# A change to a kernel

A Trainium2 kernel in raw Bass. Each change is traced through the code before it is run; then its result is given, and at the end why.

## The inputs

From the reference program:

~~~python
D_MODEL = 1024
BATCH = 1
SEQ = 512
DEPTH = 2
CHUNK = 64
Q_BLOCK = 128
EPS = 1e-6
ROPE_THETA = 10000.0
CONV_DIM = D_MODEL
CONV_W = 3
SSD_HEADS = 16
SSD_HEAD_DIM = 64
SSD_DIM = SSD_HEADS * SSD_HEAD_DIM
SSD_GROUPS = 2
SSD_STATE = 64
SSD_CONV_W = 4
SSD_CONV_DIM = SSD_DIM + 2 * SSD_GROUPS * SSD_STATE
IN_EVEN = 3 * CONV_DIM + SSD_DIM + SSD_CONV_DIM + SSD_HEADS
MIX_EVEN = CONV_DIM + SSD_DIM
DIFF_HEADS = 8
DIFF_HEAD_DIM = 64
D_FF = 2816
N_EXPERTS = 8
TOP_K = 2
MOE_BLOCK = 128
N_EVEN = (DEPTH + 1) // 2
N_ODD = DEPTH // 2
kernel_name = "hybrid_conv_ssd_diffattn_moe_trunk"
~~~

The reference program's inputs, by name, type and shape:

~~~text
x: float32 [1, 512, 1024]
even_norm_mix: float32 [1, 1024]
even_w_in: float32 [1, 1024, 5392]
even_conv_w: float32 [1, 3, 1024]
ssd_conv_w: float32 [1, 4, 1280]
ssd_conv_b: float32 [1, 1280]
ssd_dt_bias: float32 [1, 16]
ssd_a_log: float32 [1, 16]
ssd_d: float32 [1, 16]
ssd_norm_g: float32 [1, 1024]
even_w_out: float32 [1, 2048, 1024]
even_norm_ffn: float32 [1, 1024]
ffn_w_gate: float32 [1, 1024, 2816]
ffn_w_up: float32 [1, 1024, 2816]
ffn_w_down: float32 [1, 2816, 1024]
odd_norm_mix: float32 [1, 1024]
attn_w_qkv: float32 [1, 1024, 3072]
attn_q_norm: float32 [1, 64]
attn_k_norm: float32 [1, 64]
attn_lambda_q1: float32 [1, 64]
attn_lambda_k1: float32 [1, 64]
attn_lambda_q2: float32 [1, 64]
attn_lambda_k2: float32 [1, 64]
attn_sub_norm: float32 [1, 128]
attn_w_o: float32 [1, 1024, 1024]
odd_norm_ffn: float32 [1, 1024]
moe_w_router: float32 [1, 1024, 8]
moe_w_gate: float32 [1, 8, 1024, 2816]
moe_w_up: float32 [1, 8, 1024, 2816]
moe_w_down: float32 [1, 8, 2816, 1024]
~~~

## The kernel

This version passes the check below. Parts that the changes do not touch are left out, as marked.

~~~python
import math
import numpy as np
import concourse.bass as bass
from concourse import mybir
F32 = mybir.dt.float32
F32R = mybir.dt.float32r
BF16 = mybir.dt.bfloat16
I32 = mybir.dt.int32
U32 = mybir.dt.uint32
ALU = mybir.AluOpType
ACT = mybir.ActivationFunctionType
AX = mybir.AxisListType
P = 128
D = 1024
SEQ = 512
NT = SEQ // P
KD = D // P
# ... lines 18 to 22 left out
SSD_HEADS, SSD_HD, SSD_N = 16, 64, 64
GROUP_HEADS = SSD_HEADS // 2
XBC_TILES = (D + 4 * SSD_N) // P
COL_CG, COL_HV, COL_Z, COL_XBC = D, 2 * D, 3 * D, 4 * D
COL_END = 4 * D + XBC_TILES * P + SSD_HEADS
# ... lines 28 to 59 left out
U_DT = U_XBC + XBC_TILES
# ... lines 61 to 72 left out
R_CONV, R_SCONV, R_SBIAS = 0, 3 * KD, 3 * KD + 4 * XBC_TILES
R_GAIN = R_SBIAS + XBC_TILES
R_FIRST = R_GAIN + KD
N_COLS = R_FIRST + KD
def build_trunk(nc, t, h_slots):
    base = (nc.sbuf_base + LINE - 1) // LINE * LINE
    top = nc.sbuf_usable_end
    def place(name, shape, dtype, offset):
        n = int(np.prod(shape[1:])) * 4
        assert base + offset + n <= top, (name, base + offset + n - top)
        return nc.alloc_sbuf_tensor_at(name, shape, dtype, offset=base + offset), offset + n
    x_sb, o = place("x_sb", [P, NT, D], F32, 0)
    act_a_hi, o = place("act_a_hi", [P, KD, SEQ], F32R, o)
    act_a_lo, o_b = place("act_a_lo", [P, KD, SEQ], F32R, o)
    act_b_hi, o = place("act_b_hi", [P, KD, SEQ], F32R, o_b)
    act_b_lo, o = place("act_b_lo", [P, KD, SEQ], F32R, o)
    raw, o = place("raw", [P, RAW_SLOTS, UNIT], F32, o)
    w_hi, o = place("w_hi", [P, HL_SLOTS, UNIT], F32R, o)
    w_lo, o = place("w_lo", [P, HL_SLOTS, UNIT], F32R, o)
    gain, o = place("gain", [P, D], F32, o)
    htmp, o = place("htmp", [P, D], F32, o)
    ident, o = place("ident", [P, P], F32, o)
    t_incl, o = place("t_incl", [P, P], F32, o)
    t_gt, o = place("t_gt", [P, P], F32, o)
    ones, o = place("ones", [P, P], F32, o)
    cols, o = place("cols", [P, 96], F32, o)
    small, o = place("small", [P, 64], F32, o)
    stat, o = place("stat", [P, 64], F32, o)
    scratch = (o + LINE - 1) // LINE * LINE
    xbcT, o = place("xbcT", [P, XBC_TILES, SEQ], F32, scratch)
    zs, o = place("zs", [P, NT, D], F32, o)
    xs, o = place("xs", [P, D], F32, o)
    b_tok, o = place("b_tok", [P, P], F32, o)
    xdt, o = place("xdt", [P, D], F32, o)
    xw, o = place("xw", [P, D], F32, o)
    spans, o = place("spans", [P, 2, 4, P], F32R, o)
# ... lines 109 to 120 stand in the diff
    dt_rows, o2 = place("dt_rows", [P, SEQ], F32, o2)
    root_diag, o2 = place("root_diag", [P, NT, P], F32, o2)
    assert o2 <= o_xs + 4 * D * 4 + P * 4
    x_feat, _ = place("x_feat", [P, KD, SEQ], F32, scratch + XBC_TILES * SEQ * 4)
    root_sb, root_sq = gain[:, 0:SEQ], gain[:, SEQ:2 * SEQ]
    y_gain, _ = place("y_gain", [P, D], F32, scratch)
    htmp3, o2 = place("htmp3", [P, D], F32, scratch + 65536 - D * 4)
    normed = {2: (htmp, htmp3), 3: (htmp, htmp3)}
    ff_hi, o = place("ff_hi", [P, HALF_FT, SEQ], F32R, scratch)
    ff_lo, o = place("ff_lo", [P, HALF_FT, SEQ], F32R, o)
    ff_gate, o = place("ff_gate", [P, 2, SEQ], F32, o)
    ff_val, o = place("ff_val", [P, 2, SEQ], F32, o)
    q_tok, o = place("q_tok", [P, NT, D], F32, scratch)
    k_tok, o = place("k_tok", [P, NT, D], F32, o)
    v_tok, o = place("v_tok", [P, NT, D], F32, o)
    trig, o = place("trig", [P, NT, 2, 32], F32, o)
    rot_c, o = place("rot_c", [P, 2, NT, HD], F32, o)
    rot_s, o = place("rot_s", [P, 2, NT, HD], F32, o)
    att_small, o = place("att_small", [P, 8 * HD], F32, o)
    head_ss, o = place("head_ss", [P, 64], F32, o)
    rot_tmp, rot_sum = htmp[:, 0:SEQ], htmp[:, SEQ:2 * SEQ]
    sq_tmp, _ = place("sq_tmp", [P, SEQ], F32, scratch + 65536 - 4096)
    qT, o = place("qT", [P, KD, SEQ], F32, o_b)
    kT, o = place("kT", [P, KD, SEQ], F32, o)
    probs, o = place("probs", [P, 2, 2, SEQ], F32, scratch)
    diff, o = place("diff", [P, 2, SEQ], F32, o)
    diffT, o = place("diffT", [P, 2, SEQ], F32, o)
    soft, o = place("soft", [P, 4, 8], F32, scratch + 65536)
    mask, _ = place("mask", [P, P + 64], BF16, o)
    o_tok, o = place("o_tok", [P, NT, D], F32, scratch + NT * D * 4)
    h_tok, _ = place("h_tok", [P, NT, ROW], F32, 5 * NT * D * 4 - NT * INFO * 4)
    hT, _ = place("hT", [P, KD, SEQ], F32, 3 * NT * D * 4)
    sq_dump, _ = place("sq_dump", [P, D], F32, scratch)
    ps = nc.alloc_psum_tensor("ps", [P, 8, 512], F32)
    def tile_of(n, j):
        return NT - 1 - j if n == 4 else j
    def flat(ap):
        return ap.bitcast(F32)
    sems = {}
    def sem(name):
        sems[name] = nc.alloc_semaphore(name)
        return sems[name]
    unit_in = [sem(f"unit_in{i}") for i in range(RAW_SLOTS)]
    hi_done, lo_done, unit_used = sem("hi_done"), sem("lo_done"), sem("unit_used")
    x_in = [sem(f"x_in{i}") for i in range(NT)]
    cols_in, small_in, gain_in = sem("cols_in"), sem("small_in"), sem("gain_in")
    feat_in = [sem(f"feat_in{i}") for i in range(KD // 2)]
    att_in = sem("att_in")
    masks_ready, pads_ready = sem("masks_ready"), sem("pads_ready")
    slots_zeroed = sem("slots_zeroed")
    feat_hi, feat_lo, diag_made, root_spread = sem("feat_hi"), sem("feat_lo"), sem("diag_made"), sem("root_spread")
    rms_done, h_ready = sem("rms_done"), sem("h_ready")
    turned, hi_ev, lo_ev = sem("turned"), sem("hi_ev"), sem("lo_ev")
    xbc_conv, xbc_silu = sem("xbc_conv"), sem("xbc_silu")
    dt_evac, dt_turned, dt_exp = sem("dt_evac"), sem("dt_turned"), sem("dt_exp")
    dt_made = sem("dt_made")
    z_evac = sem("z_evac")
# ... lines 178 to 184 stand in the diff
    dx_ready, y_evac, y_sq, y_rms = sem("dx_ready"), sem("y_evac"), sem("y_sq"), sem("y_rms")
    acc_evac, v_evac = sem("acc_evac"), sem("v_evac")
    ff_silu, ff_mul, ff_hi_done, ff_lo_done = sem("ff_silu"), sem("ff_mul"), sem("ff_hi_done"), sem("ff_lo_done")
    lam_exp, qk_sq, qk_rms, qk_ready = sem("lam_exp"), sem("qk_sq"), sem("qk_rms"), sem("qk_ready")
    qk_root = sem("qk_root")
    qkv_done, qk_turned, qk_evac = sem("qkv_done"), sem("qk_turned"), sem("qk_evac")
    scores_done, bias_ready, exp_done, diff_ready = (sem("scores_done"), sem("bias_ready"),
                                                     sem("exp_done"), sem("diff_ready"))
    diff_turned, diffT_ready, heads_out, heads_evac = (sem("diff_turned"), sem("diffT_ready"),
                                                       sem("heads_out"), sem("heads_evac"))
    o_sq, o_rms, o_normed = sem("o_sq"), sem("o_rms"), sem("o_normed")
    tile_sum = sem("tile_sum")
    moe_rms, h_made, h_turned, hT_made = sem("moe_rms"), sem("h_made"), sem("h_turned"), sem("hT_made")
    hT_last, router_ready, lgT_done, lgT_kept = sem("hT_last"), sem("router_ready"), sem("lgT_done"), sem("lgT_kept")
    items = [(pair, i) for half in range(2) for i in reversed(range(NT)) for pair in range(4 * half, 4 * half + 4)]
    N = len(items)
    VALUE_STEP = 3
    O_STEP = 22
    TURN_O, SCORE = 1, 4
    def score_bank(n):
        return SCORE + 2 * (n % 2)
    def value_piece(n):
        p = n - VALUE_STEP
        return (p % 8 // 2, 2 * (p // 8) + p % 2) if 0 <= p < 16 else None
    def feature_unit(w, c):
        return w[:, c:c + P].rearrange("(k p) n -> p k n", p=P), (KD, P)
    def token_unit(w, k0, c, n=2):
        return w[k0 * P:(k0 + n) * P, c:c + 512].rearrange("(k p) n -> p k n", p=P), (n, 512)
    w_in, w_out = t["even_w_in"][0], t["even_w_out"][0]
    w_gate, w_up, w_down = t["ffn_w_gate"][0], t["ffn_w_up"][0], t["ffn_w_down"][0]
    w_qkv, w_o = t["attn_w_qkv"][0], t["attn_w_o"][0]
    units = [feature_unit(w_in, COL_XBC + P * f) for f in range(XBC_TILES)]
# ... lines 217 to 232 left out
    for s, at in enumerate((scratch, scratch + 24576, NT * D * 4 + 24576, NT * D * 4)):
# ... lines 234 to 251 left out
    def load_expert_round(sp, e, r, s):
        wg, wu, wd = w_slots[s]
        c = slice(2 * P * r, 2 * P * (r + 1))
# ... lines 255 to 266 left out
    def _(sp):
# ... lines 268 to 272 left out
        def load_small():
            for i, name in enumerate(("ssd_dt_bias", "ssd_a_log", "ssd_d")):
# ... lines 275 to 285 left out
        for u in range(N_UNITS):
# ... lines 287 to 306 left out
            if u == U_OUT + 3:
                sp.wait_ge(xs_turned, NT)
# ... lines 309 to 313 left out
            if u == U_FF + 2 * FF_HALF - 6:
                sp.wait_ge(ff_lo_done, FT)
                sp.dma_start(trig[:], t["rope"].rearrange("(t p) a c -> p t a c", p=P)).then_inc(att_in, 16)
                for i, name in enumerate(("attn_q_norm", "attn_k_norm", "attn_lambda_q1", "attn_lambda_k1",
# ... lines 318 to 324 left out
    def _(pe):
# ... lines 326 to 398 left out
        def first_features(n, u0, bank_free):
            for half in range(2):
                turned_parts(n, 2 * half + 1)
                cut = slice(256 * half, 256 * half + 256)
# ... lines 403 to 470 left out
        def scores(n):
# ... lines 472 to 479 left out
            for m in range(2):
                r = slice(64 * m, 64 * m + 64)
# ... lines 482 to 497 left out
        def heads(n):
            pair, i = items[n]
            pe.wait_ge(diffT_ready, n + 1)
            if n == 0:
                pe.wait_ge(qk_evac, 16)
                pe.wait_ge(v_evac, 4)
            else:
                pe.wait_ge(heads_evac, n)
            if n == N // 2:
                pe.wait_ge(v_evac, 8)
            for b in range(i + 1):
                mm = pe.matmul(ps[:, 3, 0:P], diffT[:, n % 2, b * P:(b + 1) * P],
                               v_tok[:, b, pair * P:(pair + 1) * P], start=(b == 0), stop=(b == i))
            mm.then_inc(heads_out, 1)
# ... lines 512 to 539 left out
        def keep_clock(n):
            for _ in range(n):
                pe.matmul(ps[:, 7, 0:P], ones[:], t_incl[:], start=True, stop=True)
# ... lines 543 to 550 left out
            for k in range(KD):
                if f == 0:
                    pe.wait_ge(feat_lo, k + 1)
                if halfway and k == KD // 2:
                    halfway()
                wh, wl = w_hi[:, s, k * P:(k + 1) * P], w_lo[:, s, k * P:(k + 1) * P]
                xh, xl = act_a_hi[:, k, :], act_a_lo[:, k, :]
                pe.matmul(ps[:, f % 4, :], wh, xh, start=(k == 0), stop=False)
                pe.matmul(ps[:, f % 4, :], wh, xl, start=False, stop=False)
                last = pe.matmul(ps[:, f % 4, :], wl, xh, start=False, stop=(k == KD - 1))
            last.then_inc(unit_used, 1)
        def spread_roots():
            pe.wait_ge(diag_made, 1)
            for tt in range(NT):
                mm = pe.matmul(ps[:, 6, tt * P:(tt + 1) * P], ones[:], root_diag[:, tt, :], start=True, stop=True)
            mm.then_inc(root_spread, 1)
        for f in range(XBC_TILES):
            xbc_unit(f, spread_roots if f == 2 else None)
        feature_out(U_DT, 4, act_a_hi, act_a_lo)
        def turn_dt(i, tile):
            if (i, tile) == (1, 0):
                pe.wait_ge(dt_evac, 1)
                for tt in range(NT):
                    mm = pe.transpose(ps[:, 5, tt * P:(tt + 1) * P], dt_rows[:, tt * P:(tt + 1) * P], ident[:])
                mm.then_inc(dt_turned, 1)
        pe.wait_ge(xbc_conv, XBC_TILES)
        token_out(G_Z, U_Z, KD, of(act_a_hi, act_a_lo), turn_dt)
        pe.wait_ge(dt_made, 1)
        def running_sums(i, tile):
            if (i, tile) == (3, 2):
                pe.wait_ge(z_evac, NT)
                pe.wait_ge(dt_made, 2)
# ... lines 583 to 588 stand in the diff
            ts = slice(c * P, (c + 1) * P)
            if c >= 1:
                pe.wait_ge(y_evac, c)
                pe.wait_ge(state_ready, c)
            else:
                pe.wait_ge(xbc_silu, XBC_TILES)
                pe.wait_ge(z_evac, 2 * NT)
# ... lines 596 to 612 stand in the diff
            pe.wait_ge(spans_ready, 4 * c + h + 1)
            if h >= 2:
                pe.wait_ge(seg_exp, 4 * c + h - 1)
            pe.matmul(ps[:, 6 + h % 2, :], sum_from[:, c * P:(c + 1) * P], spans[:, h % 2].rearrange("p a b -> p (a b)"),
                      start=True, stop=True).then_inc(seg_done, 1)
        def ssd_second(c):
            ts = slice(c * P, (c + 1) * P)
            pe.wait_ge(mix_ready, 4 * (c + 1))
            pe.wait_ge(xdt_ready, c + 1)
            pe.wait_ge(xw_ready, c + 1)
            pe.wait_ge(xs_evac, c + 1)
            for h in range(SSD_HEADS):
                q = h * SSD_HD
                pe.matmul(ps[:, 4 + h // 8, q % 512:q % 512 + SSD_HD], mix[:, h, :], xdt[:, q:q + SSD_HD],
                          start=True, stop=True)
            if c >= 1:
                for g in range(2):
# ... lines 630 to 636 stand in the diff
            mm.then_inc(ssd_out, 1)
        for a in range(KD):
            if a == 0:
                pe.wait_ge(z_evac, NT)
            else:
                pe.wait_ge(cg_evac, a)
            feature_out(U_A + 3 * a, 0, act_a_hi, act_a_lo)
            if a % 2:
                decay_sums(a // 2, 2)
            if a >= 1:
                pe.wait_ge(cghv_ready, a)
            feature_out(U_A + 3 * a + 1, 1, act_a_hi, act_a_lo)
            if a % 2:
# ... lines 650 to 655 stand in the diff
            if i in (2, 3) and tile in (1, 3):
                turn(1, 2 * i - 4 + tile // 2, lambda tt: zs[:, tt, :])
            if (i, tile) == (4, 0):
                turned_parts(1, NT - 1)
        pe.wait_ge(bg_used, KD)
        pe.wait_ge(ya_lo, KD)
        def mixed(k, tt):
            return of(act_b_hi, act_b_lo)(k, tt) if k < KD else of(act_a_hi, act_a_lo, KD)(k, tt)
        token_out(G_OUT, U_OUT, 2 * KD, mixed, turn_y)
        def turn_two(n, freed):
            pe.wait_ge(acc_evac, freed)
            turn(n, 0, normed_tile(n))
            turn(n, 1, normed_tile(n))
        token_out_last(G_OUT + 1, U_OUT + 8, 2 * KD, mixed, lambda: turn_two(2, 4))
        for half in range(2):
            u0 = U_FF + half * FF_HALF
            if half:
                pe.wait_ge(acc_evac, 12)
            else:
                first_features(2, u0, lambda i: pe.wait_ge(acc_evac, 5 + i))
            for f in range(0 if half else 2, HALF_FT):
                n = half * HALF_FT + f
                pe.wait_ge(ff_mul, n - 1)
                feature_out(u0 + 2 * f, HID_BANK[half] + 2 * (n % 2), act_a_hi, act_a_lo)
                feature_out(u0 + 2 * f + 1, HID_BANK[half] + 2 * (n % 2) + 1, act_a_hi, act_a_lo)
            if half:
                pe.wait_ge(acc_evac, 16)
            def hidden_tiles(i, tt):
                if tt == 0:
                    pe.wait_ge(ff_lo_done, HALF_FT * half + min(2 * i + 2, HALF_FT))
            token_out(G_DOWN[half], u0 + 2 * HALF_FT, HALF_FT, of(ff_hi, ff_lo), hidden_tiles)
            if half == 0:
# ... lines 688 to 726 left out
        for n in range(2, N + 3):
# ... lines 728 to 744 left out
            if n >= 3:
                heads(n - 3)
# ... lines 747 to 778 left out
        def route(tt):
            pe.wait_ge(hT_made, 2 * tt + (2 if tt < NT - 1 else 1))
            for k in range(KD):
                if tt == NT - 1 and k == 4:
                    pe.wait_ge(hT_last, 1)
                g = slice(GROUP * (k % 4), GROUP * (k % 4) + GROUP)
# ... lines 785 to 817 left out
    def _(act):
# ... lines 819 to 878 left out
                act.wait_ge(feat_in[k // 2], 16)
            act.activation(act_a_hi[:, k, :], x_feat[:, k, :], ACT.Copy, scale=cols[:, R_FIRST + k:R_FIRST + k + 1]
                           ).then_inc(feat_hi, 1)
        high_parts(1)
        for tt in range(NT):
            act.wait_ge(x_in[tt], 16)
            root_mean_square(0, tt, htmp[:])
            if tt == 1:
                high_parts(2)
        high_parts(3)
        def silu_xbc(f):
            act.wait_ge(xbc_conv, f + 1)
            act.activation(xbcT[:, f, :], xbc_acc[:, f % 2, :], ACT.Silu).then_inc(xbc_silu, 1)
        for f in range(XBC_TILES):
            high_parts(U_XBC + f + AHEAD + 1)
            silu_xbc(f)
        for g in range(2):
            high_parts(U_Z + 4 * g + AHEAD)
            if g == 0:
                high_parts(U_Z + 4)
            after(U_Z + 4 * g + 3)
            for tt in range(NT):
                act.activation(zs[:, tt, 512 * g:512 * g + 512], ps[:, 4 * g + tt, :], ACT.Silu,
                               scale=stat[:, 4 + tt:5 + tt]).then_inc(z_evac, 1)
            if g == 0:
                act.wait_ge(dt_made, 1)
                act.activation(dts[:, 3, :], dts[:, 2, :], ACT.Exp, scale=-1.0)
                act.activation(small[:, 48:64], small[:, 16:32], ACT.Exp).then_inc(dt_exp, 1)
        def ssd_first(c):
            act.wait_ge(xs_turned, c + 1)
            if c >= 1:
                act.wait_ge(ssd_out, c)
# ... lines 911 to 922 stand in the diff
            decays(c, 1)
        def decays(c, h):
            act.wait_ge(seg_done, 4 * c + h + 1)
            act.activation(mix[:, 4 * h:4 * h + 4, :], ps[:, 6 + h % 2, :].rearrange("p (a b) -> p a b", a=4),
                           ACT.Exp).then_inc(seg_exp, 1)
        def ssd_second(c):
            act.wait_ge(y_evac, c + 1)
            for g in range(2):
# ... lines 931 to 936 stand in the diff
                decays(a // 2, 2)
            high_parts(U_A + 3 * a + 2 + AHEAD)
            if a % 2:
                decays(a // 2, 3)
            act.wait_ge(unit_used, U_A + 3 * a + 3)
            act.wait_ge(bg_used, a + 1)
            act.activation(act_b_hi[:, a, :], conv_acc, ACT.Copy).then_inc(ya_hi, 1)
            if a == KD - 1:
                high_parts(U_OUT + 1 + AHEAD)
            (ssd_second if a % 2 else ssd_first)(a // 2)
        act.drain()
        act.activation(stat[:, 48:56], stat[:, 40:48], ACT.Sqrt, scale=2.0 / D,
                       bias=stat[:, 60:61]).then_inc(y_rms, 1)
        turned_high(1, act_a_hi, U_OUT)
        high_parts(U_FF - 1)
        load_root_table()
        norm_by_tile(1, 2, U_FF, lambda tt: act.wait_ge(acc_evac, 5 + tt))
        for half in range(2):
            u0 = U_FF + half * FF_HALF
            for f in range(HALF_FT):
                n = half * HALF_FT + f
                after(u0 + 2 * f)
                if n >= 2:
                    act.wait_ge(ff_mul, n - 1)
                act.activation(ff_gate[:, n % 2, :], ps[:, HID_BANK[half] + 2 * (n % 2), :], ACT.Silu).then_inc(ff_silu, 1)
                high_parts(u0 + 2 * f + 1 + AHEAD)
                act.wait_ge(ff_mul, n + 1)
                if half and f == 0:
                    act.wait_ge(unit_used, u0)
                act.activation(ff_hi[:, f, :], ff_val[:, n % 2, :], ACT.Copy).then_inc(ff_hi_done, 1)
            high_parts(min(u0 + FF_HALF - 1 + AHEAD, U_QKV - 1))
        load_root_table()
        norm_by_tile(2, 3, U_QKV, lambda tt: act.wait_ge(acc_evac, 21 + tt))
        act.wait_ge(lam_exp, 1)
        act.activation(head_ss[:, 34:36], head_ss[:, 32:34], ACT.Exp).then_inc(lam_exp, 1)
# ... lines 972 to 999 left out
        act.activation(stat[:, 62:63], stat[:, 60:61], ACT.Exp)
        def exps(n):
# ... lines 1002 to 1006 left out
            for m in range(2):
                act.activation(probs[:, n % 2, m, 0:w], ps[:, score_bank(n) + m, 0:w], ACT.Exp, scale=-1.0,
# ... lines 1009 to 1025 left out
        def high_o(j, half):
            act.wait_ge(turned, 8 * 3 + 2 * j + half + 1)
            cut = slice((NT - 1 - j) * P, (NT - j) * P)
# ... lines 1029 to 1087 left out
    def _(pool):
        made = [0]
        def low_parts(upto):
            while made[0] <= min(upto, N_UNITS - 1):
                u = made[0]
                if u == 1:
                    pool.wait_ge(lo_done, 2)
                    made[0] += 1
                    continue
                pool.wait_ge(hi_done, u + 1)
                pool.tensor_tensor(w_lo[:, u % HL_SLOTS, 0:size(u)], raw[:, u % RAW_SLOTS, 0:size(u)],
                                   flat(w_hi[:, u % HL_SLOTS, 0:size(u)]), ALU.subtract).then_inc(lo_done, 1)
                made[0] += 1
        pool.memset(ones[:], 1.0)
        pool.memset(ident[:], 0.0)
        pool.drain()
        pool.affine_select(ident[:], ident[:], [[-1, P]], ALU.not_equal, 1.0, base=0, channel_multiplier=1)
        pool.affine_select(t_incl[:], ones[:], [[1, P]], ALU.is_ge, 0.0, base=0, channel_multiplier=-1)
        pool.affine_select(t_gt[:], ones[:], [[-1, P]], ALU.is_gt, 0.0, base=0, channel_multiplier=1)
        pool.drain().then_inc(masks_ready, 1)
        pool.memset(mix[:, 0:D // P + 1, :], 0.0)
        pool.iota(state[:, 0:P], [[1, P]], base=0, channel_multiplier=0, allow_small_or_imprecise_dtypes=True)
        pool.iota(state[:, 384:385], [[0, 1]], base=0, channel_multiplier=4, allow_small_or_imprecise_dtypes=True)
        pool.drain().then_inc(masks_ready, 1)
        low_parts(U_A + AHEAD - 1)
        def heads(ap, lo, n):
            return ap[:, lo:lo + n].unsqueeze(2).to_broadcast([P, n, SSD_HD])
        def ssd_first(c):
            pool.wait_ge(xs_evac, c + 1)
            if c >= 1:
                pool.wait_ge(y_evac, c)
                pool.wait_ge(y_sq, c)
            v = xs[:].rearrange("p (h d) -> p h d", h=SSD_HEADS)
            pool.tensor_tensor(xdt[:].rearrange("p (h d) -> p h d", h=SSD_HEADS), v,
# ... lines 1122 to 1132 stand in the diff
            pool.tensor_tensor(spans[:, h % 2], sum_to[:, c * P:(c + 1) * P].unsqueeze(1).to_broadcast([P, 4, P]),
                               own_head[:, 4 * h:4 * h + 4].unsqueeze(2).to_broadcast([P, 4, P]), ALU.mult).then_inc(spans_ready, 1)
        def ssd_second(c):
            pool.wait_ge(ssd_out, c + 1)
            pool.tensor_tensor(xw[:].rearrange("p (h d) -> p h d", h=SSD_HEADS),
                               xs[:].rearrange("p (h d) -> p h d", h=SSD_HEADS),
                               heads(small, 32, 16), ALU.mult).then_inc(dx_ready, 1)
        pool.wait_ge(small_in, 48)
        pool.wait_ge(dt_made, 3)
        for a in range(KD):
            if a == 0:
                log_decays(0, 0)
                log_decays(0, 1)
            low_parts(U_A + 3 * a + 2 + AHEAD)
            pool.wait_ge(ya_hi, a + 1)
            pool.tensor_tensor(act_b_lo[:, a, :], conv_acc, flat(act_b_hi[:, a, :]),
                               ALU.subtract).then_inc(ya_lo, 1)
            if a % 2 and a < KD - 1:
                log_decays(a // 2 + 1, 0)
                log_decays(a // 2 + 1, 1)
            (ssd_second if a % 2 else ssd_first)(a // 2)
        pool.iota(iota_e, [[1, 8]], base=0, channel_multiplier=0, allow_small_or_imprecise_dtypes=True)
        pool.iota(iota_w, [[1, 16]], base=0, channel_multiplier=0, allow_small_or_imprecise_dtypes=True)
        pool.iota(rt[:, 396:400], [[P, NT]], base=-int(NO_TOKEN), channel_multiplier=1, allow_small_or_imprecise_dtypes=True)
        pool.iota(rt[:, 596:597], [[0, 1]], base=1, channel_multiplier=1, allow_small_or_imprecise_dtypes=True)
        pool.memset(w_router[:], 0.0)
        low_parts(U_FF + AHEAD - 1)
        for half in range(2):
            u0 = U_FF + half * FF_HALF
            for f in range(HALF_FT):
                n = half * HALF_FT + f
                low_parts(u0 + 2 * f + 1 + AHEAD)
                pool.wait_ge(ff_hi_done, n + 1)
# ... lines 1166 to 1187 left out
    def _(dve):
        def turned_low(n, tt, hi, lo, scale=1.0):
            cut = slice(tile_of(n, tt) * P, (tile_of(n, tt) + 1) * P)
# ... lines 1191 to 1257 left out
        for f in range(XBC_TILES):
            w = [col(R_SCONV + XBC_TILES * j + f) for j in range(4)]
# ... lines 1260 to 1262 left out
            if f >= 2:
                dve.wait_ge(xbc_silu, f - 1)
# ... lines 1265 to 1272 left out
        dve.wait_ge(dt_turned, 1)
        dve.wait_ge(small_in, 48)
        v3 = dts[:, 0, :].rearrange("p (t h) -> p t h", t=NT)
        dve.tensor_tensor(v3, ps[:, 5, :].rearrange("p (t c) -> p t c", t=NT)[:, :, P - 16:P],
                          small[:, 0:16].unsqueeze(1).to_broadcast([P, NT, 16]), ALU.add)
        dve.drain()
        dve.scalar_tensor_tensor(dts[:, 2, :], dts[:, 0, :], -1.0, dts[:, 0, :], ALU.mult,
                                 ALU.max).then_inc(dt_made, 1)
        dve.wait_ge(dt_exp, 1)
        u, r, q, s = dts[:, 3, :], dts[:, 4, :], dts[:, 5, :], dts[:, 6, :]
        dve.tensor_scalar(r, u, 2.0, None, ALU.add)
        dve.drain()
        dve.reciprocal(r, r)
        dve.drain()
        dve.tensor_tensor(r, r, u, ALU.mult)
        dve.drain()
        dve.tensor_tensor(q, r, r, ALU.mult)
        dve.drain()
        dve.tensor_scalar(s, q, 1.0 / 17, None, ALU.mult)
        for m in (15, 13, 11, 9, 7, 5, 3):
            dve.drain()
            dve.scalar_tensor_tensor(s, s, 1.0 / m, q, ALU.add, ALU.mult)
        dve.drain()
        dve.scalar_tensor_tensor(s, s, 1.0, r, ALU.add, ALU.mult)
        dve.drain()
        dve.tensor_scalar(s, s, 2.0, None, ALU.mult)
        dve.drain()
        dve.scalar_tensor_tensor(dts[:, 0, :], dts[:, 0, :], 0.0, s, ALU.max, ALU.add)
        dve.drain()
        dve.scalar_tensor_tensor(dts[:, 1, :].rearrange("p (t h) -> p t h", t=NT), v3, -1.0,
                                 small[:, 48:64].unsqueeze(1).to_broadcast([P, NT, 16]), ALU.mult,
                                 ALU.mult)
        dve.drain()
# ... lines 1306 to 1311 stand in the diff
        dve.wait_ge(masks_ready, 2)
        dve.reduce_sum(own_head, ident[:].rearrange("p (q r) -> p r q", q=4)[:, 0:SSD_HEADS, :], AX.X)
        dve.tensor_scalar(first[64:96, :], four_p[64:96, :], -320.0, None, ALU.add)
        dve.tensor_scalar(first[96:P, :], four_p[96:P, :], -384.0, None, ALU.add)
        dve.drain()
        dve.reduce_sum(chosen, own_head, AX.X)
        dve.drain()
        dve.tensor_scalar(rest, chosen, -1.0, 1.0, ALU.mult, ALU.add)
        dve.drain()
        dve.tensor_scalar(own_head, own_head, rest, None, ALU.add)
        dve.tensor_tensor(first[half, :], first[half, :], rest[half, :], ALU.mult)
        dve.drain()
        dve.tensor_scalar(past[half, :], first[half, :], 4.0, None, ALU.add)
        dve.tensor_scalar(below[half, :], number[half, :], first[half, :], None, ALU.is_lt)
        dve.drain()
        dve.tensor_scalar(upto[half, :], number[half, :], past[half, :], rest[half, :], ALU.is_lt, ALU.mult)
        dve.drain()
        dve.tensor_tensor(upto[half, :], upto[half, :], below[half, :], ALU.subtract)
        dve.tensor_scalar(below[half, :], below[half, :], -65536.0, None, ALU.mult)
# ... lines 1331 to 1336 stand in the diff
        dve.tensor_scalar(sum_from[0:32, :], sum_to[0:32, :], -1.0, None, ALU.mult)
        dve.tensor_tensor(sum_from[32:64, :], sum_to[32:64, :], ps[32:64, 3, :], ALU.subtract)
        dve.tensor_tensor(sum_to[96:P, :], ps[96:P, 3, :], sum_to[96:P, :], ALU.subtract)
        dve.drain()
        dve.memset(sum_to[0:64, :].bitcast(F32), 1.0)
        s_tl = sum_to[half, :].rearrange("p (t l) -> p t l", t=NT)
# ... lines 1343 to 1351 stand in the diff
        def weigh(c, h):
            dve.wait_ge(seg_exp, 4 * c + h + 1)
            m = mix[:, 4 * h:4 * h + 4, :]
            dve.scalar_tensor_tensor(m, m, 1.0, cbm[:, h // 2, :].unsqueeze(1).to_broadcast([P, 4, P]),
                                     ALU.min, ALU.mult).then_inc(mix_ready, 1)
        def ssd_second(c):
            def grouped(ap):
                return ap.rearrange("p (h d) -> p h d", h=GROUP_HEADS)
# ... lines 1360 to 1377 stand in the diff
            for g in range(2):
                dve.tensor_tensor(xw[:, 512 * g:512 * g + 512], ps[:, 4 + g, :], xw[:, 512 * g:512 * g + 512], ALU.add)
            dve.drain()
            if c >= 1:
                dve.tensor_tensor(xw[:], xw[:], xdt[:], ALU.add)
                dve.drain()
            dve.tensor_tensor(zs[:, c, :], zs[:, c, :], xw[:], ALU.mult).then_inc(y_evac, 1)
        for a in range(KD):
            w = [col(R_CONV + KD * j + a) for j in range(3)]
            if a % 2:
                weigh(a // 2, 2)
            dve.wait_ge(unit_used, U_A + 3 * a + 1)
            dve.tensor_tensor(cg_sb, ps[:, 0, :], root_sq, ALU.mult).then_inc(cg_evac, 1)
            dve.wait_ge(unit_used, U_A + 3 * a + 2)
            dve.drain()
            v = ps[:, 1, :]
            dve.tensor_tensor(v, v, cg_sb, ALU.mult)
            if a >= 1:
                dve.wait_ge(ya_lo, a)
            dve.drain()
            dve.tensor_scalar(conv_acc, v, w[2], None, ALU.mult)
            if a % 2:
                weigh(a // 2, 3)
            for j in (1, 2):
                dve.drain()
                ins = dve.scalar_tensor_tensor(conv_acc[:, j:SEQ], v[:, 0:SEQ - j], w[2 - j], conv_acc[:, j:SEQ],
                                               ALU.mult, ALU.add)
            ins.then_inc(cghv_ready, 1)
            dve.wait_ge(unit_used, U_A + 3 * a + 3)
            g = ps[:, 2, :]
            dve.tensor_tensor(g, g, root_sb, ALU.mult)
            dve.drain()
            dve.tensor_tensor(conv_acc, g, conv_acc, ALU.mult).then_inc(bg_used, 1)
# ... lines 1411 to 1443 left out
        for i in range(2):
            g1, g2 = att_small[:, HD * i:HD * i + 32], att_small[:, HD * i + 32:HD * i + 64]
            b1, b2 = (g.unsqueeze(1).to_broadcast([P, NT, 32]) for g in (g1, g2))
# ... lines 1447 to 1466 left out
        for g in range(4):
            dst, i = (q_tok, k_tok)[g // 2], g // 2
            for tt in range(NT):
                n = 4 * g + tt
                bank = ps[:, tt, :].rearrange("p (h d) -> p h d", h=8)
                c3 = rot_c[:, i, tt, :].unsqueeze(1).to_broadcast([P, 8, HD])
# ... lines 1473 to 1478 left out
                dve.tensor_tensor(tmp[:, :, 0:32], bank[:, :, 32:64],
                                  s3[:, 0:32].unsqueeze(1).to_broadcast([P, 8, 32]), ALU.mult)
                dve.tensor_tensor(tmp[:, :, 32:64], bank[:, :, 0:32],
                                  s3[:, 32:64].unsqueeze(1).to_broadcast([P, 8, 32]), ALU.mult).then_inc(acc_evac, 1)
# ... lines 1483 to 1487 left out
                dve.tensor_tensor(dst[:, tt, 512 * (g % 2):512 * (g % 2) + 512].rearrange("p (h d) -> p h d", h=8),
                                  tot, head_ss[:, 16:24].unsqueeze(2).to_broadcast([P, 8, HD]),
# ... lines 1490 to 1514 left out
        def norm_o(j, half):
# ... lines 1516 to 1519 left out
            dve.tensor_tensor(v, v, head_ss[:, c:c + 4].unsqueeze(2).to_broadcast([P, 4, P]), ALU.mult
                              ).then_inc(o_normed, 1)
        def low_o(j, half):
            cut = slice((NT - 1 - j) * P, (NT - j) * P)
# ... lines 1524 to 1571 left out
        dve.tensor_tensor(w_router[:, :, 0:E], w_router[:, :, 0:E], gain_col.unsqueeze(2).to_broadcast([P, KD, E]), ALU.mult
# ... lines 1573 to 1597 left out
    return dict(block=block, acc_evac=acc_evac, soft_end=scratch + 65536 + 1024, h_tok=h_tok, h_made=h_made, norm_h=norm_h, moe_ss=moe_ss, scratch=scratch, x_sb=x_sb, sem=sem, place=place, ps=ps, gain=gain, gain_in=gain_in, ident=ident, ones=ones,
                t_incl=t_incl, stat=stat, w_slots=w_slots, gate_in=gate_in, up_in=up_in, down_in=down_in,
                rt=rt, idx=idx, top_i=top_i, pass_t=pass_t, load_expert_round=load_expert_round,
                t_moe=(t["moe_w_gate"][0], t["moe_w_up"][0], t["moe_w_down"][0]))
def build_experts(nc, out, h_slots, acc_evac, soft_end, x_sb, sem, place, ps, gain, gain_in, ident, ones, t_incl, stat,
# ... lines 1603 to 1720 left out
    def _(sp):
# ... lines 1722 to 1726 left out
        def load_small(t):
# ... lines 1728 to 1742 left out
            for r in range(S_CHUNKS):
                c = slice(512 * r, min(512 * r + 512, FT * P))
# ... lines 1745 to 1796 left out
    def _(pe):
# ... lines 1798 to 1802 left out
        pe.matmul(ps[:, 7, 64:96], ones[:], sel, start=True, stop=True)
        pe.matmul(ps[:, 7, 0:32], t_incl[:], sel, start=True, stop=False, skip_group_check=True)
        for u in range(1, NT):
            mm = pe.matmul(ps[:, 7, 8 * u:32], ones[:], sel[:, 0:32 - 8 * u], start=False, stop=(u == NT - 1),
# ... lines 1807 to 1824 left out
        def turn_x_rest(bank=6):
# ... lines 1826 to 1829 left out
        def turn_y(lo, n, bank=6):
# ... lines 1831 to 1833 left out
        def hidden_tile(f, bank, s, width, first=False):
# ... lines 1835 to 1893 left out
        def small_pass(t):
# ... lines 1895 to 1918 left out
            def hidden_cols(u0, r, bank, half, then=None):
                n = 512 if r < S_CHUNKS - 1 else 256
                per = 1024 // n
                for i in range(chunk_units(r)):
                    wait_low(pe, u0 + i)
                    for j in range(per):
                        k = per * i + j
                        mm = products(ps[:, bank, 0:n], xh[:, k, :], xl[:, k, :], u0 + i, slice(n * j, n * j + n),
# ... lines 1927 to 1945 left out
            def down_rows(r, then=None):
# ... lines 1947 to 1949 left out
                for i in range(chunk_units(r)):
                    wait_low(pe, u0 + i)
                    c = slice(i * P, (i + 1) * P)
                    for h in range(2):
                        mm = products(ps[:, h, :], s_hid_hi[:, r % 2, c], s_hid_lo[:, r % 2, c], u0 + i,
                                      slice(512 * h, 512 * h + 512), r == 0 and i == 0, 4 * r + i == FT - 1)
# ... lines 1956 to 2032 left out
    def _(act):
        act.wait_ge(gate_diff, 1)
        act.activation(gdiff[:, 4:8], gdiff[:, 0:4], ACT.Exp).then_inc(gate_exp, 1)
# ... lines 2036 to 2042 left out
        def copy_y(dst, rows, gates, bank=6):
# ... lines 2044 to 2047 left out
        def copy_wide_main(w, bank=6):
# ... lines 2049 to 2053 left out
        def copy_wide_rest(w, bank=6):
# ... lines 2055 to 2232 left out
    def _(dve):
        dve.drain()
        for k in range(2):
            dve.tensor_copy(chosen[:, 4 * k:4 * k + 4].unsqueeze(2), top_i[:, :, k:k + 1])
        dve.drain()
        dve.tensor_tensor(onehot.rearrange("p (j e) -> p j e", j=8), iota_e.unsqueeze(1).to_broadcast([P, 8, 8]),
                          chosen.unsqueeze(2).to_broadcast([P, 8, 8]), ALU.is_equal)
# ... lines 2240 to 2243 left out
        dve.tensor_tensor(gdiff[:, 0:4].unsqueeze(2), top3[:, :, 1:2], top3[:, :, 0:1], ALU.subtract)
# ... lines 2245 to 2263 left out
        dve.tensor_tensor(w3, w3, first_e.unsqueeze(1).to_broadcast([P, NT, E]), ALU.mult)
# ... lines 2265 to 2271 left out
        dve.tensor_tensor(work.rearrange("p (e j) -> p e j", e=8), key.unsqueeze(1).to_broadcast([P, 8, 8]),
                          key.unsqueeze(2).to_broadcast([P, 8, 8]), ALU.is_gt)
# ... lines 2274 to 2313 left out
        dve.tensor_tensor(o3d, r3, width_e.unsqueeze(1).to_broadcast([P, NT, E]), ALU.is_gt)
        dve.drain()
        dve.tensor_tensor(o3d, o3d, delta_e.unsqueeze(1).to_broadcast([P, NT, E]), ALU.mult)
        dve.drain()
        dve.tensor_tensor(r3, r3, base_e.unsqueeze(1).to_broadcast([P, NT, E]), ALU.add)
# ... lines 2319 to 2321 left out
        dve.tensor_tensor(work.rearrange("p (k j) -> p k j", k=2), onehot.rearrange("p (k j) -> p k j", k=2),
                          rank.unsqueeze(1).to_broadcast([P, 2, 32]), ALU.mult)
# ... lines 2324 to 2358 left out
        for c, v in enumerate((token_f, gate[:, 4:8])):
# ... lines 2360 to 2386 left out
        def copy_x_rest(dst, bank=6):
# ... lines 2388 to 2442 left out
        def add_last_rows():
            dve.wait_ge(last_got, 16)
            for h in range(2):
                dve.wait_ge(s_y_copied, 2 * (SMALL - 1) + h + 1)
                c = slice(512 * h, 512 * h + 512)
# ... lines 2448 to 2506 left out
def build(nc, t, out):
    h_slots = nc.dram_tensor("h_slots", (MAXPASS * CAP, ROW), F32, kind="Internal").ap()
# ... lines 2509 to 2517 left out
def kernel(**inputs):
# ... lines 2519 to 2522 left out
    for name in INPUTS:
        a = np.ascontiguousarray(inputs[name])
        arrays[f"in_{name}"] = a
        t[name] = nc.dram_tensor(f"in_{name}", a.shape, mybir.dt.from_np(a.dtype), kind="ExternalInput").ap()
# ... lines 2527 to 2529 left out
    for name in ("x_features", "columns"):
        t[name] = nc.dram_tensor(f"in_{name}", arrays[f"in_{name}"].shape, F32, kind="ExternalInput").ap()
    t["rope"] = nc.dram_tensor("in_rope", (SEQ, 2, HD // 2), F32, kind="ExternalInput").ap()
    out = nc.dram_tensor("out_x", (1, SEQ, D), F32, kind="ExternalOutput").ap()
    build(nc, t, out)
    return run_bass_kernel_spmd(nc, [arrays], core_ids=[0]).results[0]["out_x"]
~~~

## The check

Each version is built for the chip and then run in the instruction-level simulator with its race detector on. The run must end, and the outputs must be finite and agree with the reference within bounds. A version can fail by a data race, a semaphore race, a deadlock, NaN or inf, wrong values, a read of memory that it has not written, or a refusal by the build. The simulator fills memory that was never written with NaN and refuses most reads of bytes that still belong to an earlier tile.

## Change 1, to the kernel above

~~~diff
--- before.py
+++ after.py
@@ -109,12 +109,12 @@
     mix, o = place("mix", [P, SSD_HEADS, P], F32, o)
     cbm, o = place("cbm", [P, 2, P], F32, o)
     state, o = place("state", [P, 512], F32, o)
-    es, o = place("es", [P, 48], F32, o)
     dts, o = place("dts", [P, 8, NT * SSD_HEADS], F32, o)
     o_conv = o
     conv_in, o = place("conv_in", [P, 520], F32, o_conv)
     conv_acc, cg_sb = htmp[:, 0:SEQ], htmp[:, SEQ:2 * SEQ]
     sum_from, sum_to = act_b_hi[:, KD - 1, :], act_b_lo[:, KD - 1, :]
+    es = dts[:, 3:6, :].rearrange("p a b -> p (a b)")
     own_head, logs_again = dts[:, 7, 0:SSD_HEADS], conv_in[:, 8:8 + SEQ]
     o_xs = scratch + XBC_TILES * SEQ * 4 + NT * D * 4
     xbc_acc, o2 = place("xbc_acc", [P, 2, SEQ], F32, o_xs)
@@ -178,7 +178,7 @@
     sums_done = sem("sums_done")
     cg_evac, cghv_ready, bg_used, ya_hi, ya_lo = (sem("cg_evac"), sem("cghv_ready"), sem("bg_used"),
                                                   sem("ya_hi"), sem("ya_lo"))
-    xs_turned, ssd_small, seg_done = sem("xs_turned"), sem("ssd_small"), sem("seg_done")
+    xs_turned, c_apart, seg_done = sem("xs_turned"), sem("c_apart"), sem("seg_done")
     xs_evac, es_ready, seg_exp = sem("xs_evac"), sem("es_ready"), sem("seg_exp")
     spans_ready, xdt_ready, xw_ready = sem("spans_ready"), sem("xdt_ready"), sem("xw_ready")
     mix_ready, ssd_out, state_ready = sem("mix_ready"), sem("ssd_out"), sem("state_ready")
@@ -583,6 +583,8 @@
                 for c in range(NT):
                     d = logs_again[:, c * P:(c + 1) * P]
                     mm = pe.matmul(ps[:, 3, c * P:(c + 1) * P], d, t_incl[:], start=True, stop=True)
+                for kind, summed in enumerate((t_incl, t_gt, ones)):
+                    mm = pe.matmul(ps[:, 2, kind * 64:kind * 64 + 64], summed[:], dts[:, 1, :], start=True, stop=True)
                 mm.then_inc(sums_done, 1)
         token_out(G_Z + 1, U_Z + 4, KD, of(act_a_hi, act_a_lo), running_sums)
         def ssd_first(c):
@@ -596,17 +598,9 @@
                 pe.wait_ge(dt_made, 3)
             for f in range(KD):
                 pe.transpose(ps[:, 4 + f // 4, (f % 4) * P:(f % 4 + 1) * P], xbcT[:, f, ts], ident[:])
+            pe.wait_ge(c_apart, c + 1)
+            pe.matmul(ps[:, 3, P:3 * P], xbcT[:, KD, ts], cbm[:].rearrange("p g t -> p (g t)"), start=True, stop=True)
             pe.transpose(ps[:, 3, 0:P], xbcT[:, KD, ts], ident[:]).then_inc(xs_turned, 1)
-            d = dts[:, 1, c * 16:c * 16 + 16]
-            pe.matmul(ps[:, 3, 128:144], t_incl[:], d, start=True, stop=True)
-            pe.matmul(ps[:, 3, 144:160], t_gt[:], d, start=True, stop=True)
-            pe.matmul(ps[:, 3, 160:176], ones[:], d, start=True, stop=True)
-            for g in range(2):
-                r = slice(64 * g, 64 * g + 64)
-                pe.drain()
-                mm = pe.matmul(ps[:, 3, 192 + P * g:192 + P * g + P], xbcT[r, KD, ts], xbcT[r, KD + 1, ts],
-                               start=True, stop=True)
-            mm.then_inc(ssd_small, 1)
             decay_sums(c, 0)
             decay_sums(c, 1)
         def decay_sums(c, h):
@@ -630,7 +624,6 @@
                     r = slice(64 * g, 64 * g + 64)
                     mm = pe.matmul(ps[:, 6 + g, :], xbcT[r, KD + 1, ts], state[r, :], start=True, stop=True)
             if c < NT - 1:
-                pe.wait_ge(es_ready, c + 1)
                 for g in range(2):
                     r = slice(64 * g, 64 * g + 64)
                     mm = pe.matmul(ps[r, 3, :], b_tok[:, r], xw[:, 512 * g:512 * g + 512], start=True, stop=True)
@@ -650,6 +643,8 @@
                 decay_sums(a // 2, 3)
             if a >= 1:
                 pe.wait_ge(bg_used, a)
+            else:
+                pe.wait_ge(es_ready, 1)
             feature_out(U_A + 3 * a + 2, 2, act_a_hi, act_a_lo)
             (ssd_second if a % 2 else ssd_first)(a // 2)
         def turn_y(i, tile):
@@ -911,12 +906,7 @@
                 act.wait_ge(dx_ready, c)
             act.activation(xs[:, 0:512], ps[:, 4, :], ACT.Copy)
             act.activation(xs[:, 512:1024], ps[:, 5, :], ACT.Copy)
-            act.wait_ge(ssd_small, c + 1)
             act.activation(b_tok[:], ps[:, 3, 0:P], ACT.Copy).then_inc(xs_evac, 1)
-            if c >= 1:
-                act.wait_ge(y_evac, c)
-                act.wait_ge(state_ready, c)
-            act.activation(es[:], ps[:, 3, 128:176], ACT.Exp).then_inc(es_ready, 1)
             if c == 0:
                 act.wait_ge(slots_zeroed, 16 * ((h_slots.shape[0] + P - 1) // P))
             decays(c, 0)
@@ -931,6 +921,8 @@
                 act.activation(xw[:, 512 * g:512 * g + 512], zs[:, c, 512 * g:512 * g + 512], ACT.Square,
                                accum_out=stat[:, 40 + 2 * c + g:41 + 2 * c + g])
             act.drain().then_inc(y_sq, 1)
+        act.wait_ge(sums_done, 1)
+        act.activation(es, ps[:, 2, 0:3 * NT * SSD_HEADS], ACT.Exp).then_inc(es_ready, 1)
         for a in range(KD):
             high_parts(U_A + 3 * a + AHEAD)
             if a % 2:
@@ -1122,11 +1114,11 @@
                                heads(dts[:, 0], c * 16, 16), ALU.mult).then_inc(xdt_ready, 1)
             log_decays(c, 2)
             log_decays(c, 3)
-            pool.wait_ge(es_ready, c + 1)
+            pool.wait_ge(es_ready, 1)
             pool.drain()
             pool.tensor_tensor(xw[:].rearrange("p (h d) -> p h d", h=SSD_HEADS),
                                xdt[:].rearrange("p (h d) -> p h d", h=SSD_HEADS),
-                               heads(es, 16, 16), ALU.mult).then_inc(xw_ready, 1)
+                               heads(es, 64 + 16 * c, 16), ALU.mult).then_inc(xw_ready, 1)
         def log_decays(c, h):
             if 4 * c + h >= 2:
                 pool.wait_ge(seg_done, 4 * c + h - 1)
@@ -1306,6 +1298,13 @@
         dve.tensor_copy(logs_again.rearrange("p (t q h) -> p t q h", t=NT, q=4)[:, :, :, 0:16],
                         dts[:, 1, :].rearrange("p (t h) -> p t h", t=NT).unsqueeze(2).to_broadcast([P, NT, 4, 16])
                         ).then_inc(dt_made, 1)
+        def c_apart_for(c):
+            dve.memset(cbm[64:P, 0, :], 0.0)
+            dve.memset(cbm[0:64, 1, :], 0.0)
+            dve.tensor_copy(cbm[0:64, 0, :], xbcT[0:64, KD + 1, c * P:(c + 1) * P])
+            dve.tensor_copy(cbm[64:P, 1, :], xbcT[64:P, KD + 1, c * P:(c + 1) * P])
+            dve.drain().then_inc(c_apart, 1)
+        dve.wait_ge(xbc_silu, XBC_TILES)
         number, below, upto, four_p, chosen, rest, first, past = (state[:, 0:P], state[:, P:2 * P], state[:, 2 * P:3 * P],
                                                                   *(state[:, 384 + i:385 + i] for i in range(5)))
         half = slice(64, P)
@@ -1331,6 +1330,7 @@
         dve.drain()
         dve.tensor_scalar(sum_from[half, :].rearrange("p (t l) -> p t l", t=NT),
                           upto[half, :].unsqueeze(1).to_broadcast([64, NT, P]), chosen[half, :], None, ALU.add)
+        c_apart_for(0)
         dve.wait_ge(sums_done, 1)
         dve.tensor_copy(sum_to, ps[:, 3, :])
         dve.drain()
@@ -1343,9 +1343,9 @@
         dve.tensor_tensor(s_tl, s_tl, below[half, :].unsqueeze(1).to_broadcast([64, NT, P]), ALU.add)
         dve.drain().then_inc(dt_made, 1)
         def ssd_first(c):
-            dve.wait_ge(es_ready, c + 1)
-            for g in range(2):
-                dve.tensor_tensor(cbm[:, g, :], ps[:, 3, 192 + P * g:192 + P * g + P], t_incl[:], ALU.mult)
+            dve.wait_ge(xs_turned, c + 1)
+            dve.tensor_tensor(cbm[:], ps[:, 3, P:3 * P].rearrange("p (g t) -> p g t", g=2),
+                              t_incl[:].unsqueeze(1).to_broadcast([P, 2, P]), ALU.mult)
             dve.drain()
             weigh(c, 0)
             weigh(c, 1)
@@ -1360,18 +1360,21 @@
             def spread(rows, lo):
                 return es[rows, lo:lo + 8].unsqueeze(2).to_broadcast([rows.stop - rows.start, 8, SSD_HD])
             every = slice(0, P)
+            if c < NT - 1:
+                c_apart_for(c + 1)
+            dve.wait_ge(es_ready, 1)
             dve.wait_ge(ssd_out, c + 1)
             if c >= 1:
                 for g in range(2):
                     y = xdt[:, 512 * g:512 * g + 512]
-                    dve.tensor_tensor(grouped(y), grouped(ps[:, 6 + g, :]), spread(every, 8 * g), ALU.mult)
+                    dve.tensor_tensor(grouped(y), grouped(ps[:, 6 + g, :]), spread(every, 16 * c + 8 * g), ALU.mult)
             if c < NT - 1:
                 if c == 0:
                     dve.tensor_copy(state[:], ps[:, 3, :]).then_inc(state_ready, 1)
                 else:
                     for g in range(2):
                         r = slice(64 * g, 64 * g + 64)
-                        dve.tensor_tensor(grouped(state[r, :]), grouped(state[r, :]), spread(r, 32 + 8 * g), ALU.mult)
+                        dve.tensor_tensor(grouped(state[r, :]), grouped(state[r, :]), spread(r, 128 + 16 * c + 8 * g), ALU.mult)
                     dve.drain()
                     dve.tensor_tensor(state[:], ps[:, 3, :], state[:], ALU.add).then_inc(state_ready, 1)
             dve.wait_ge(dx_ready, c + 1)
~~~

### Trace

1. The hunks in order.
   - Placement: the `es` tensor (192 B) goes. `es` becomes a view of `dts` rows 3 to 5, 192 columns. `dts` and `conv_in` slide down 192 B.
   - Semaphores: `ssd_small` is replaced by `c_apart`.
   - PE `running_sums`: three matmuls into bank 2, columns 0:192, before `sums_done`.
   - PE `ssd_first`: waits `c_apart`, does one 256-column matmul into bank 3 columns 128:384, then the transpose with `xs_turned`. The small matmuls and their `pe.drain()` calls go.
   - PE `ssd_second`: the `es_ready` wait goes. At a = 0 a wait `es_ready >= 1` precedes the bank 2 write.
   - ACT: the waits `ssd_small`, `y_evac`, `state_ready` and the per-chunk Exp go. One Exp from bank 2 precedes the loop.
   - Pool: `es_ready` 1, offset 64+16c.
   - DVE: new `c_apart_for`, called for 0 and then in `ssd_second` for c+1. `ssd_first` waits `xs_turned` instead of `es_ready`. New offsets 16c+8g and 128+16c+8g.

2. Does the `es` view lose live data? `dts` rows 3, 4, 5 hold `u`, `r`, `q`. The log1p chain ends before `dts[:, 1, :]` is written, and the copy that raises `dt_made` to 2 follows a drain. PE waits `dt_made >= 2` before the sums, and ACT waits `sums_done >= 1` before writing. Rows 0, 1 and 7 are outside the view. The DVE reads of `u`, `r`, `q` are over. Closed.

3. Do the columns agree? Kind 0 (`t_incl`) gives 0:64, kind 1 (`t_gt`) 64:128, kind 2 (`ones`) 128:192; chunk c sits at 16c. Pool takes 64+16c, at c = 3 112:128. DVE takes 16c+8g, at c = 3, g = 1 56:64. The state decay takes 128+16c+8g, at c = 2, g = 1 168:176. These match the old 16, 0 and 32 bases. The Exp is [128, 192] on both sides. Correct.

4. Is bank 2 free? The first z half used banks 0 to 3, and `running_sums` waits `z_evac >= NT`. The second half uses 4 to 7. ACT reads bank 2 after `sums_done`, while DVE copies bank 3, another bank. The next write of bank 2 is `feature_out(U_A + 2, 2, ...)`, and at a = 0 `pe.wait_ge(es_ready, 1)` precedes it. Closed by that wait.

5. Can that wait hang? ACT reaches the Exp after `after(U_Z + 7)`, so PE has gone through the second z half, sums included. The sums need `dt_made` 2, which DVE raises before its new `xbc_silu` wait. ACT finishes all silus before the z loop. No cycle at a = 0. For c ≥ 1, `c_apart` reaches c+1 in DVE `ssd_second(c - 1)`, before that step waits `ssd_out >= c`; PE posts it earlier than its own `ssd_first(c)`. No hang.

6. Is the new product right? `cbm` holds C rows 0:64 in block 0 and 64:128 in block 1, zeros elsewhere. The two memsets and two copies cover 2 × 128 partitions with no overlap, and `dve.drain().then_inc(c_apart, 1)` follows. Stationary `xbcT[:, KD, ts]` [128, 128] and moving [128, 256] give each group's 64-row product. 256 fp32 columns fit one bank. The C tile is written: `dve.wait_ge(xbc_silu, XBC_TILES)`.

7. Is `cbm` overwritten early? DVE writes the masked product after `xs_turned >= c+1`, whose transpose follows the matmul, and matmuls complete in order. The memsets for c+1 follow `weigh(c, 3)` on the same DVE queue, with drains between. PE no longer reads it then. Closed.

8. Bank 3 writes. c = 0: PE waits `dt_made >= 3`, posted by a DVE drain after its bank 3 reads. c = 1: `state_ready >= 1` follows the DVE read. PE `ssd_second(c)` writes bank 3 after `xs_evac >= c+1` (the ACT read) and `mix_ready >= 4(c+1)`, behind the `cbm` product. The removed PE `es_ready` wait is covered by these two.

9. Other removed waits. ACT lost `y_evac` and `state_ready`, which guarded `es` against overwriting; `es` is now written once. `xs`, `b_tok` and `mix` remain behind `ssd_out >= c` and `dx_ready >= c`. Pool's `xw` write stays behind `y_evac >= c` and `y_sq >= c`. These removals are harmless.

10. Who reads bank 3 after `xs_turned >= c+1`? At c = 0, ACT passes that wait, copies banks 4 and 5, then runs `act.activation(b_tok[:], ps[:, 3, 0:P], ACT.Copy).then_inc(xs_evac, 1)`. DVE passes `dve.wait_ge(xs_turned, c + 1)` and runs `dve.tensor_tensor(cbm[:], ps[:, 3, P:3 * P]...)`. Both use bank 3, all four quadrants. Does any line order them? Before, DVE waited `es_ready >= c+1`, and ACT posted that after both its bank 3 reads. Now `es_ready` is posted once, before the loop. DVE `ssd_first` never waits `xs_evac`, and its `weigh` wait on `seg_exp` comes after the bank 3 read. ACT has no wait on the `cbm` product before `b_tok`.

11. Do disjoint columns and two reads excuse it? The Trainium skill's PSUM page makes ScalarE and VectorE accesses to one bank and quadrant a collision, reads against reads and disjoint columns included, with wrong data for the readers. ACT's two 512-column copies probably let DVE finish first when both start together, but no semaphore fixes the order. The pair recurs at c = 1, 2 and 3. The bytes differ and neither writes, so a detector looking only at bytes would not object; one working by bank would.

12. Space and later aliases. `dts` now spans scratch+65024 to 67072 and `conv_in` ends at 69152, less than before. `htmp3` belongs to the later norms. The offsets of the Pool's `rt` and `w_router` are left out, so an overlap with the `es` view in the last chunk cannot be checked.

13. Weighing. Sums, offsets, bank 2 and the `cbm` reuse all close on printed waits. The one open place is bank 3, read by ACT for `b_tok` and by DVE for `cbm` behind the same `xs_turned` count. It is possible rather than certain in time, but unordered in every chunk. The forecast is a PSUM bank conflict, first met at c = 0. The doubt is whether two reads of different columns are reported.

Verdict before the run: it fails with a data race (chance of passing: 41 in 100).

### Result

The version failed with a data race.

~~~text
PsumBankConflict: PSUM bank conflict (core 0): Activation READ(ps) and the earlier DVE READ(ps) both use PSUM bank 3, partitions 0-31, and nothing orders them: the earlier instruction is DVE instruction #122 and engine Activation is only synchronized with DVE instructions through #121.
Prior Instruction I-7814 : DVE TensorTensor wait:S[xs_turned]>=1 out=[dt.float32@cbm_74_set:[[256, 128], [1, 256]]] in=[dt.float32@ps_set+1664:[[4096, 128], [1, 256]], dt.float32@t_incl_60_set:[[128, 128], [0, 2], [1, 128]]] op=AluOpType.mult 
Current Instruction I-5839 : ACT Activation out=[dt.float32@b_tok_69_set:[[128, 128], [1, 128]]] in=[dt.float32@ps_set+1536:[[4096, 128], [1, 128]], 0, 1, 0] func=ActivationFunctionType.Copy  update:S[xs_evac]++1
~~~

## Trying a fix

Step 10 found it: the message's ACT read at `ps_set+1536` feeds `b_tok`, the DVE read at `+1664` feeds `cbm`, both in bank 3 behind `xs_turned`. DVE must wait for `xs_evac`, which ACT posts on its last bank 3 read; that covers every chunk.

~~~diff
--- before.py
+++ after.py
@@ -1344,5 +1344,5 @@
         dve.drain().then_inc(dt_made, 1)
         def ssd_first(c):
-            dve.wait_ge(xs_turned, c + 1)
+            dve.wait_ge(xs_evac, c + 1)
             dve.tensor_tensor(cbm[:], ps[:, 3, P:3 * P].rearrange("p (g t) -> p g t", g=2),
                               t_incl[:].unsqueeze(1).to_broadcast([P, 2, P]), ALU.mult)
~~~

The `cbm` read now follows the `b_tok` read, and through ACT's own `xs_turned` wait it still follows the matmul that reads `cbm`. ACT needs only earlier-chunk counts and `bg_used`, which DVE posts first, so no cycle appears. The later bank 3 write waits `mix_ready`. The remaining risk is a hidden second fault, chiefly Pool's `rt` or `w_router`, at left-out offsets, overlapping the `es` view while DVE reads it in the last chunk. Chance of passing: 82 in 100.

The patched version passed the check.

The pass confirms the order in all four chunks; the patched version was not run on a chip. It cures the fault; since `xs_evac` is posted last, the `cbm` product now also follows ACT's copies from banks 4 and 5. "DVE must wait" is too strong: a wait in ACT on the `cbm` product would order them too. "ACT needs only earlier-chunk counts and `bg_used`" is false: it also waits `unit_used` and `xs_turned >= c + 1`, which PE posts without this DVE wait.

## Why change 1 failed

The rule is in the Trainium skill's PSUM page: ScalarE and VectorE accesses to one bank and quadrant collide, reads included. Before the change, DVE waited `es_ready >= c + 1`, which ACT posted after its `b_tok` copy. The change replaced that wait with `xs_turned >= c + 1`, which orders the DVE read only after PE. A chip that overlaps the reads raises `PSUM_COLLISION` and mostly returns wrong data to the readers; the overlap depends on timing.

The trace in hindsight. The forecast of the trace was right, and steps 10 and 11 decided it. The run settles step 11's doubt, since both accesses are reported as READ; its guess that DVE probably goes first agrees with "the earlier DVE READ(ps)". Step 12 left an overlap of `rt` or `w_router` with the `es` view open because their offsets are left out; the patched version keeps that placement and passed, so no fault showed there.

To carry over. When a change moves or removes an operation whose semaphore another engine waited on, list every access in that PSUM bank which the old wait also ordered, reads against reads and disjoint columns included.
